# A change to a kernel

A Trainium2 kernel in raw Bass. Each change is traced through the code before it is run; then its result is given, and at the end why.

## The inputs

From the reference program:

~~~python
D_MODEL = 1024
BATCH = 1
SEQ = 1024
DEPTH = 1
CTX_LEN = 256
GRID_W = 64
N_MOD = 6
EPS = 1e-6
GLA_HEADS = 4
GLA_DK = 64
GLA_DV = 128
GLA_LR = 16
GLA_TAU = 16.0
GLA_CHUNK = 64
ML_HEADS = 4
ML_DH = 128
ML_CHUNK = 64
CONV_K = 3
N_GROUPS = 4
EXP_PER_GROUP = 8
N_EXPERTS = N_GROUPS * EXP_PER_GROUP
TOP_K = 2
D_EXPERT = 512
MOE_BLOCK = 128
GLA_QK_W = GLA_HEADS * GLA_DK
GLA_V_W = GLA_HEADS * GLA_DV
ML_W = ML_HEADS * ML_DH
MIX_W = GLA_V_W + ML_W
IN_SPLITS = (GLA_QK_W, GLA_QK_W, GLA_V_W, GLA_V_W, 2 * GLA_LR, 2 * ML_W, ML_W, ML_W, 2 * ML_HEADS, 2 * ML_HEADS)
IN_W = sum(IN_SPLITS)
MIX_WIDTH = 512
N_BRANCH = 4
MLA_HEADS = 8
QK_NOPE = 64
QK_ROPE = 32
V_HEAD = 64
Q_LORA = 384
KV_LORA = 256
ROPE_THETA = 10000.0
Q_BLOCK = 128
POOL_WINDOWS = (2, 4, 8, 16)
POOL_GROUP = MIX_WIDTH // 4
SSD_HEADS = 8
SSD_HEADDIM = 64
SSD_GROUPS = 2
SSD_STATE = 64
SSD_CHUNK = 128
CONV_WIDTH = 4
SSD_XBC = SSD_HEADS * SSD_HEADDIM + 2 * SSD_GROUPS * SSD_STATE
LRU_BLOCKS = 8
def setup_inputs(seed=0):
    out = dict(first_inputs(seed))
    for name, value in second_inputs(seed + 1).items():
        if name != "x":
            out[name + "_2"] = value
    return out
def setup_inputs(seed=0):
    import zlib
    import numpy as np
    out = dict(_drawn_inputs(seed))
    spreads = {}
    factors = {'ml_conv_b': 8.0,
     'ml_i_b': 8.0,
     'ml_norm_g': 3.014,
     'router_group_b': 3.49,
     'router_expert_b': 4.253,
     'q_norm_2': 8.0,
     'kv_norm_2': 8.0,
     'ssd_conv_b_2': 48.168,
     'ssd_d_2': 39.336,
     'lru_conv_b_2': 12.986,
     'lru_b_a_2': 200.0,
     'lru_b_i_2': 64.0,
     'g_ple_2': 200.0,
     'pool_scale_2': 5.961,
     'ssd_dt_bias_2': 64.0,
     'ssd_a_log_2': 8.0,
     'ssd_norm_2': 8.0,
     'lru_w_a_2': 2.925,
     'g_mlp_2': 3.628}
    for name, (base, spread) in spreads.items():
        noise = np.random.default_rng([zlib.crc32(name.encode()), seed]).standard_normal(out[name].shape)
        drawn = base * np.exp(spread * noise) if base else spread * noise
        out[name] = __import__('jax').numpy.asarray(drawn.astype(out[name].dtype))
    for name, factor in factors.items():
        out[name] = (out[name] * factor).astype(out[name].dtype)
    return out
~~~

## The kernel

This version passes the check below. Parts that the changes do not touch are left out, as marked.

~~~python
import math
from contextlib import ExitStack
import numpy as np
import concourse.bass as bass
from concourse import mybir
F32 = mybir.dt.float32
I32 = mybir.dt.int32
F32R = mybir.dt.float32r
U32 = mybir.dt.uint32
ALU = mybir.AluOpType
ACT = mybir.ActivationFunctionType
AX = mybir.AxisListType
P = 128
# ... lines 14 to 18 left out
CH = 128
NCC, NCX = CTX // CH, SEQ // CH
NCH = NCC + NCX
# ... lines 22 to 24 left out
NE, NG, EG, DE = 32, 4, 8, 512
# ... lines 26 to 37 left out
    def sb(self, name, shape, dt=F32):
        return self.stack.enter_context(self.nc.sbuf_tensor(f"{self.name}_{name}", shape, dt))
    def ps(self, name, shape=(P, BANK)):
# ... lines 41 to 49 left out
    def then(self, ins):
        ins.then_inc(self.sem, 1)
        self.n = self.n + 1
        self.eng.wait_ge(self.sem, self.n)
# ... lines 54 to 95 left out
ML_H, ML_D = 4, 128
# ... lines 97 to 101 left out
class Head:
# ... lines 103 to 112 left out
        self.pm, self.ps, self.slab = banks[0], banks[1:4], banks[4:8]
# ... lines 114 to 132 left out
    def scalar(self, act):
        S = self.nc.scalar
        act.wait_ge(self.c_in, 48)
        S.activation(self.cs[:], self.cs[:], ACT.Silu).then_inc(self.silu, 1)
        for i, (a, m) in enumerate(self.ARRIVALS):
            act.wait_ge(self.x_in[i], 16)
            for k in range(KD):
# ... lines 140 to 142 left out
                S.activation(self.sq[k % 2][:, 0:m] if k else self.acc[:, a:a + m], self.x[:, k, a:a + m], ACT.Square).then_inc(self.squared, 1)
        for i, (a, m) in enumerate(self.ARRIVALS):
            act.wait_ge(self.meant, i + 1)
            S.activation(self.rs[:, a:a + m], self.rs[:, a:a + m], ACT.Sqrt).then_inc(self.rooted, 1)
# ... lines 147 to 154 left out
    def tensor(self, pe):
        pe.wait_ge(self.silu, 1)
        mm_ = self.nc.tensor.matmul
        for n in range(2 * self.SLABS):
            if n in (1, 2, 3):
                a, m = self.ARRIVALS[n - 1]
                pe.wait_ge(self.gathered, (KD - 1) * n)
                mm_(self.ps[n - 1][:, 0:m], self.C["ones"][:], self.acc[:, a:a + m], start=True, stop=True).then_inc(self.summed, 1)
# ... lines 163 to 172 left out
    def vector(self, dve):
        V, st = self.nc.vector, Steps(dve, self.own)
        gain, shift, mod = self.gain, self.shift, self.mod
        for i, (a, m) in enumerate(self.ARRIVALS):
            for k in range(1, KD):
                dve.wait_ge(self.squared, i * KD + k + 1)
# ... lines 179 to 184 left out
        for i, (a, m) in enumerate(self.ARRIVALS):
            dve.wait_ge(self.rooted, i + 1)
            V.reciprocal(self.rs[:, a:a + m], self.rs[:, a:a + m]).then_inc(self.inverted, 1)
            dve.wait_ge(self.inverted, i + 1)
            for k in range(KD):
                V.tensor_tensor(self.x[:, k, a:a + m], self.x[:, k, a:a + m], self.rs[:, a:a + m], ALU.mult).then_inc(self.scaled, 1)
# ... lines 191 to 197 left out
        dve.wait_ge(self.scaled, 3 * KD)
# ... lines 199 to 228 left out
class Inputs:
    def __init__(self, nc, s, A, R, hh, hl, banks):
# ... lines 231 to 236 left out
        self.filled, self.begun, self.taken, self.rounded, self.turned, self.placed = (
            s.sem("z_" + n) for n in ("filled", "begun", "taken", "rounded", "turned", "placed"))
        self.w_in, self.split, self.used, self.stored = s.sems("w_in", 2), s.sems("split", 2), s.sems("used", 2), s.sems("z_stored", 3)
        self.made = self.moved = 0
        self.first = len(self.pieces) - sum(map(sum, MEMORY_FILLS))
        self.bank = [i % 3 if i < self.first else i % 2 for i in range(len(self.pieces))]
# ... lines 243 to 269 left out
    def multiply(self, pe, count=1):
        for i in range(self.made, min(self.made + count, len(self.pieces))):
# ... lines 272 to 283 left out
            mm.then_inc(self.used[j] if last else self.begun, 1)
# ... lines 285 to 312 left out
    def arrived(self, eng, i):
# ... lines 314 to 316 left out
        else:
            eng.wait_ge(self.begun, sum(not p[3] for p in self.pieces[:i + 1]))
    def take(self, act, count, to=None):
        S = self.nc.scalar
# ... lines 321 to 366 left out
        self.stored = s.sems("e_stored", 3)
# ... lines 368 to 414 left out
class GridConv:
    TILES, QUERIES, ROWS = 8, 4, SEQ // GRID_W
    def __init__(self, nc, s, q, A, R, w, b):
# ... lines 418 to 421 left out
        self.consts, self.zeroed, self.summed, self.own, self.gated, self.stored = (
            s.sem("c_" + n) for n in ("consts", "zeroed", "summed", "own", "gated", "stored"))
# ... lines 424 to 440 left out
        V, j, rows = self.nc.vector, n % 2, self.ROWS
        st = Steps(dve, self.own, self.steps)
# ... lines 443 to 458 left out
    def gate(self, act, n):
        act.wait_ge(self.summed, n + 1)
        cut = slice(0 if n >= self.QUERIES else CTX, TOT)
        self.nc.scalar.activation(self.out[:, cut], self.out[:, cut], ACT.Silu, bias=self.b[:, n:n + 1]).then_inc(self.gated, 1)
        act.wait_ge(self.gated, n + 1)
        act.dma_start(self.R["mqk"][n][:, cut], self.out[:, cut]).then_inc(self.stored, 16)
class Linear:
# ... lines 466 to 502 left out
    def gates_vector(self, dve, C):
        V, st = self.nc.vector, Steps(dve, self.own)
# ... lines 505 to 509 left out
        for n in range(4):
# ... lines 511 to 528 left out
            first, rest = (slice(0, NCC), slice(NCC, NCH)) if d == 0 else (slice(NCC - 1, None, -1), slice(NCH - 1, NCC - 1, -1))
# ... lines 530 to 544 left out
        S, u = self.nc.scalar, self.u
# ... lines 546 to 550 left out
        S, g, u, f = self.nc.scalar, self.g, self.u, self.f
# ... lines 552 to 570 left out
    def step_tensor(self, pe, n, fills):
        mm_, pa, pk, pst = self.nc.tensor.matmul, self.pa, self.pk, self.pst
# ... lines 573 to 588 left out
        if i >= 0:
            pe.wait_ge(self.masked, i * 2 + 2)
# ... lines 591 to 604 left out
    def step_vector(self, dve, n, between):
        V = self.nc.vector
        st = Steps(dve, self.own, self.done + 3 * n)
        i = n - NCC
        factor = lambda f, rows=slice(0, P): self.fac[rows, n, :, :, f].rearrange("p d t -> p (d t)").unsqueeze(2)
        if i >= 0:
# ... lines 611 to 613 left out
            for d in range(2):
                V.copy_predicated(self.att[:, :, d], self.C["keep"][:, d].unsqueeze(1).unsqueeze(1).broadcast_to([P, 2, 2, CH]),
                                  self.pa[:, :, d * 2 * CH:(d + 1) * 2 * CH].rearrange("p b (h t) -> p b h t", t=CH)).then_inc(self.masked, 1)
# ... lines 617 to 649 left out
class Memory:
    W = ML_D + 1
    def __init__(self, nc, s, q, A, R, Z, banks, C, earlier):
        self.nc, self.A, self.R, self.Z, self.C, self.earlier = nc, A, R, Z, C, earlier
# ... lines 654 to 671 left out
        self.rows_up, self.args, self.exps, self.qk_done, self.kt_done, self.q_in, self.weighed, self.kw_done, self.gave, self.arg_own, self.stored = (
            s.sems("m_" + n, 2) for n in ("rows_up", "args", "exps", "qk_done", "kt_done", "q_in", "weighed", "kw_done", "gave", "arg_own", "stored"))
# ... lines 674 to 684 left out
        V, st = self.nc.vector, Steps(dve, self.own)
# ... lines 686 to 718 left out
        S = self.nc.scalar
# ... lines 720 to 725 left out
        S = self.nc.scalar
# ... lines 727 to 743 left out
    def tensor(self, pe, fills):
        mm_, Z, H = self.nc.tensor.matmul, self.Z, ML_H
# ... lines 746 to 749 left out
        pe.wait_ge(Z.taken, Z.first)
# ... lines 751 to 792 left out
        S, Z = self.nc.scalar, self.Z
# ... lines 794 to 812 left out
    def vector(self, dve):
        V, H, W = self.nc.vector, ML_H, self.W
        heads = lambda x: x.rearrange("p (h t) -> p h t", h=H)
        three = lambda x: x[:, 0:3 * W].rearrange("p (h t) -> p h t", t=W)
        both = lambda x: x[:, 0:2 * W].rearrange("p (d t) -> p d t", t=W)
        wide = lambda x, w=CH: x.unsqueeze(2).broadcast_to([P, x.shape[1], w])
# ... lines 819 to 823 left out
        st = Steps(dve, self.own, self.steps)
        dve.wait_ge(self.in_, 32)
        for n in range(NCH):
# ... lines 827 to 841 left out
            for d in range(2):
                e = n if i < 0 else i * 3 + NCC
                if i >= 0:
# ... lines 845 to 848 left out
                    V.scalar_tensor_tensor(self.arg[d][:], heads(self.Q[d][:]), scale, self.arg[d][:], ALU.mult, ALU.mult).then_inc(self.weighed[d], 1)
                dve.wait_ge(self.exps[d], e + (1 if i < 0 else 3))
                dve.wait_ge(self.kt_done[d], n + 1)
                V.scalar_tensor_tensor(self.kw[d][:], heads(self.X[d][:]), scale, wide(self.kd[:, d, 0]), ALU.mult, ALU.mult).then_inc(self.kw_done[d], 1)
# ... lines 853 to 855 left out
            for d in range(2):
                V.tensor_tensor(self.state[:, d], self.state[:, d], wide(self.kd[:, d, 1], W), ALU.mult).then_inc(self.decayed, 1)
            if i >= 0:
# ... lines 859 to 866 left out
                for d in range(2):
                    if i:
                        dve.wait_ge(self.stored[d], 16 * i)
                    V.tensor_tensor(self.o[:, d, 0:3], three(self.Q[d])[:, :, 0:ML_D], wide(self.den[:, d, 0:3]), ALU.mult).then_inc(self.given, 1)
                V.tensor_tensor(self.o[:, :, 3], both(self.EQ)[:, :, 0:ML_D], wide(self.den[:, :, 3]), ALU.mult).then_inc(self.given, 1)
# ... lines 872 to 886 left out
def first_scans(nc, A, R, mod, C):
    with Stage(nc, "zs") as s:
# ... lines 889 to 902 left out
        with nc.Block() as block:
            @block.sync
            def _(sp):
                def first():
# ... lines 907 to 1023 left out
class Bridge:
    H, NO, NW, NB, NT, NU = 8, 3, 3, 2, 3, 2 * KD
# ... lines 1026 to 1040 left out
        self.L, self.em, self.top = s.sb("L", [P, NCX, NG + NE]), s.sb("em", [P, NCX, NE]), s.sb("top", [P, NCX, 8])
        self.topi, self.topf = s.sb("topi", [P, NCX, 8], U32), s.sb("topf", [P, NCX, 2])
        self.hot, self.both, self.cum = s.sb("hot", [P, NCX, 2, NE]), s.sb("both", [P, NCX, NE]), s.sb("cum", [P, NCX, NE])
# ... lines 1044 to 1052 left out
        self.ids, self.first, self.tokf = s.sb("ids", [P, NE]), s.sb("first", [P, NG]), s.sb("tokf", [P, NCX])
# ... lines 1054 to 1077 left out
    def load(self, sp):
# ... lines 1079 to 1085 left out
        def gates(c):
            if c:
                sp.wait_ge(self.gated, 4)
# ... lines 1089 to 1179 left out
    def tensor(self, pe):
        T, C, mod = self.nc.tensor, self.C, self.mod
        E = NG + NE
        def turn(c):
            pe.wait_ge(self.normed, c + 1)
            if c >= 2:
                pe.wait_ge(self.gated, c - 1)
# ... lines 1187 to 1291 left out
    def scalar(self, act):
        S = self.nc.scalar
        def square(c):
            act.wait_ge(self.added, c + 1)
            S.activation(self.out[c % self.NO][:, 1], self.out[c % self.NO][:, 0], ACT.Square).then_inc(self.squared, 1)
# ... lines 1297 to 1304 left out
        def root(c):
            act.wait_ge(self.meant, c + 1)
            S.activation(self.ss[:, c], self.ss[:, c], ACT.Sqrt).then_inc(self.rooted, 1)
        def round_(c):
            act.wait_ge(self.gated, c + 1)
# ... lines 1310 to 1319 left out
        def squared(u):
# ... lines 1321 to 1419 left out
    def vector(self, dve):
        V, mod, H = self.nc.vector, self.mod, self.H
        st = Steps(dve, self.own)
        heads = lambda x: x.rearrange("p (h e) -> p h e", h=H)
# ... lines 1424 to 1434 left out
        def add(c):
            o = self.out[c % self.NO]
            dve.wait_ge(self.o_in[c], 32)
            V.tensor_tensor(o[:, 0], o[:, 0], o[:, 1], ALU.add).then_inc(self.added, 1)
        def reduce(c):
            dve.wait_ge(self.squared, c + 1)
            V.tensor_reduce(self.ss[:, c], heads(self.out[c % self.NO][:, 1]), AX.X, ALU.add).then_inc(self.reduced, 1)
            dve.wait_ge(self.reduced, c + 1)
            V.tensor_scalar(self.ss[:, c], self.ss[:, c], 1.0 / CH, EPS, ALU.mult, ALU.add).then_inc(self.meant, 1)
        def norm(c):
            dve.wait_ge(self.rooted, c + 1)
# ... lines 1446 to 1449 left out
            V.tensor_tensor(heads(self.y[c % 2][:]), heads(self.out[c % self.NO][:, 0]), self.ss[:, c].unsqueeze(2).broadcast_to([P, H, CH]), ALU.mult).then_inc(self.normed, 1)
        def gate(c):
# ... lines 1452 to 1456 left out
            V.tensor_tensor(self.t[c % 2][:], self.pt[c % 2][:].rearrange("p b (n t) -> p (b n) t", t=CH), self.gate[:, :, c % 4 * CH:(c % 4 + 1) * CH], ALU.mult).then_inc(self.gated, 1)
# ... lines 1458 to 1478 left out
        def logits(c):
# ... lines 1480 to 1482 left out
            for j in range(4):
                V.scalar_tensor_tensor(self.L[:, 4 * c + j, :], self.sm[:, 64 * (j + 1):64 * (j + 1) + NG + NE], self.rc[:, 4 * c + j:4 * c + j + 1], self.rb[:], ALU.mult, ALU.add).then_inc(self.l_done, 1)
            dve.wait_ge(self.l_done, 4 * c + 4)
        def choose(c):
# ... lines 1487 to 1489 left out
            wide = lambda x, n=NG: x.unsqueeze(2).broadcast_to([P, 4, n])
# ... lines 1491 to 1521 left out
        def soften(c):
            s = slice(4 * c, 4 * c + 4)
            V.tensor_tensor(self.e5[:, s, NG], self.top[:, s, 1], self.top[:, s, 0], ALU.subtract).then_inc(self.parted, 1)
            V.tensor_tensor(self.e5[:, s, 0:NG], self.L[:, s, 0:NG], self.gm[:, s].unsqueeze(2).broadcast_to([P, 4, NG]), ALU.subtract).then_inc(self.parted, 1)
# ... lines 1526 to 1662 left out
def experts(nc, A, R, C, B):
    U = 4 * D
    with Stage(nc, "ex") as s:
# ... lines 1666 to 1672 left out
        px, py, pg, pu, pt = s.ps("px", [P, 2 * BANK]), s.ps("py", [P, 2 * BANK]), s.ps("pg"), s.ps("pu"), s.ps("pt")
        carry = s.sb("carry", [P, 1])
        idx_in, scattered, stored = s.sem("idx_in"), s.sem("scattered"), s.sems("stored", 2)
# ... lines 1676 to 1679 left out
        with nc.Block() as block:
# ... lines 1681 to 1683 left out
            def _(sp):
# ... lines 1685 to 1688 left out
                first = sp.value_load(owner[0:1, 1:2], min_val=0, max_val=NE - 1)
# ... lines 1690 to 1885 left out
SH, SHD, SDN = 8, 64, 64
# ... lines 1887 to 1890 left out
class Join:
    NR = 3
    def __init__(self, nc, s, q, A, R, C, high, rest, gains, banks):
# ... lines 1894 to 1902 left out
        self.ps, self.pr, self.pf = banks[4], (banks[7], banks[2]), banks[0:2]
        self.got, self.x_in = s.sems("j_got", self.NR), s.sems("j_x_in", 4)
        (self.g_in, self.own, self.weighed, self.mixed, self.turned, self.added, self.squared, self.summed, self.meant, self.rooted, self.inverted, self.spread, self.scaled,
         self.h_high, self.ended, self.stored) = (s.sem("j_" + n) for n in (
             "g_in", "own", "weighed", "mixed", "turned", "added", "squared", "summed", "meant", "rooted", "inverted", "spread", "scaled", "h_high", "ended", "stored"))
# ... lines 1908 to 1950 left out
    def vector(self, dve):
        V, st = self.nc.vector, Steps(dve, self.own)
# ... lines 1953 to 1962 left out
        def add(t):
# ... lines 1964 to 1966 left out
            for k in range(KD):
                xs = self.x[:, k, at(t)]
                V.scalar_tensor_tensor(xs, self.pt[t % 2][k // 4][:, k % 4 * P:(k % 4 + 1) * P], self.mod[:, 5 * KD + k, 0:1], xs, ALU.mult, ALU.add).then_inc(self.added, 1)
        def mean(c):
# ... lines 1971 to 1977 left out
            dve.wait_ge(self.rooted, c + 1)
            V.reciprocal(v2, v).then_inc(self.inverted, 1)
        def scale(c, k):
            if c == 0 and k == 0:
                dve.wait_ge(self.added, KD * 4)
# ... lines 1983 to 1985 left out
            V.scalar_tensor_tensor(self.hy[k % 4][:], self.x[:, k, self.cut(c)], self.gg[:, k:k + 1], self.pr[c][:], ALU.mult, ALU.mult).then_inc(self.scaled, 1)
# ... lines 1987 to 2022 left out
    def scalar(self, act):
        S = self.nc.scalar
# ... lines 2025 to 2029 left out
        def square(t):
            act.wait_ge(self.added, KD * (t + 1))
            if t >= 2:
                act.wait_ge(self.summed, t - 1)
            S.activation(self.sq[t % 2][:].rearrange("p (k t) -> p k t", t=P), self.x[:, :, t * P:(t + 1) * P], ACT.Square).then_inc(self.squared, 1)
        def root(c):
            act.wait_ge(self.meant, 3 * c + 3)
            S.activation(self.v[:, 4 * c:4 * c + 4], self.v[:, 4 * c:4 * c + 4], ACT.Sqrt).then_inc(self.rooted, 1)
        def round_(c, k):
            act.wait_ge(self.scaled, c * KD + k + 1)
# ... lines 2040 to 2058 left out
    def tensor(self, pe, unit):
        T, C = self.nc.tensor, self.C
        def turn(t):
            pe.wait_ge(self.mixed, t + 1)
            if t >= 2:
                pe.wait_ge(self.added, KD * (t - 1))
# ... lines 2065 to 2067 left out
        def sums(t):
            pe.wait_ge(self.squared, t + 1)
# ... lines 2070 to 2099 left out
        pe.wait_ge(self.added, KD * NCX)
# ... lines 2101 to 2105 left out
class Projection:
    def __init__(self, nc, s, A, R, h, banks):
# ... lines 2108 to 2110 left out
        self.begun, self.taken, self.stored = s.sem("begun"), s.sem("u_taken"), s.sems("u_stored", 2)
# ... lines 2112 to 2129 left out
    def unit(self, pe, *ms):
# ... lines 2131 to 2135 left out
        for k in range(KD):
            for m in ms:
# ... lines 2138 to 2143 left out
                if k == KD - 1:
                    mm.then_inc(self.W.used[n % 2] if c else self.begun, 1)
# ... lines 2146 to 2150 left out
    def take(self, act, count=1):
        for m in range(self.moved, min(self.moved + count, self.total)):
# ... lines 2153 to 2155 left out
            else:
                act.wait_ge(self.begun, n + 1)
# ... lines 2158 to 2179 left out
        V, st, cosf, sinf = self.nc.vector, Steps(dve, self.own), self.cos, self.sin
# ... lines 2181 to 2201 left out
class Recurrence:
    FIRST, NEXT = 6, (4, 4, 4, 2)
    def __init__(self, nc, s, q, A, R, F, banks):
        self.nc, self.A, self.R, self.F, self.ps = nc, A, R, F, banks
# ... lines 2206 to 2211 left out
        (self.got, self.convd, self.summed, self.gated, self.ready, self.own, self.stored, self.done, self.act_own, self.gelued) = (
            s.sem("l_" + n) for n in ("got", "convd", "summed", "gated", "ready", "own", "stored", "done", "act_own", "gelued"))
# ... lines 2214 to 2227 left out
    def vector(self, dve, between):
        V, st = self.nc.vector, Steps(dve, self.own)
# ... lines 2230 to 2244 left out
        for n in range(4):
            xc, r, it = self.xc[n % 2], self.r[n % 2], self.it[n % 2]
            dve.wait_ge(self.gated, 4 * n + 4)
# ... lines 2248 to 2261 left out
    def tensor(self, pe):
        self.F.multiply(pe, self.FIRST)
        for n in range(4):
            pe.wait_ge(self.convd, n + 1)
            if n:
                pe.wait_ge(self.gated, 4 * n)
# ... lines 2268 to 2271 left out
    def scalar(self, act, between):
        S, a, t, sp8 = self.nc.scalar, self.a, self.t, self.sp8
# ... lines 2274 to 2278 left out
        for n in range(4):
            r, it = self.r[n % 2], self.it[n % 2]
            for c in range(4):
                act.wait_ge(self.summed, 4 * n + c + 1)
                dst, b = (r, self.ba) if c < 2 else (it, self.bi)
                S.activation(dst[:, c % 2 * BANK:(c % 2 + 1) * BANK], self.ps[c][:], ACT.Sigmoid, bias=b[:, n:n + 1]).then_inc(self.gated, 1)
# ... lines 2285 to 2306 left out
        self.nc, self.A, self.R, self.F, self.ps, self.buf = nc, A, R, F, banks, buf
# ... lines 2308 to 2312 left out
        self.stored = s.sems("p_stored", 2)
# ... lines 2314 to 2323 left out
        V, st, pad = self.nc.vector, Steps(dve, self.own), PAD
# ... lines 2325 to 2353 left out
                self.nc.scalar.activation(self.d[g % 2][:, c * BANK:(c + 1) * BANK], self.ps[2 * (g % 2) + c][:], ACT.Copy, scale=self.sc[:, g:g + 1]).then_inc(self.moved, 1)
            self.F.take(act, 1)
            act.wait_ge(self.moved, 2 * g + 2)
            act.dma_start(self.R["y"][4 + g], self.d[g % 2][:]).then_inc(self.stored[g % 2], 16)
    def over(self, eng):
        for j in range(2):
            eng.wait_ge(self.stored[j], 32)
class StateSpace:
    def __init__(self, nc, s, q, A, R, F, banks, C, earlier):
        self.nc, self.A, self.R, self.F, self.ps, self.C, self.earlier = nc, A, R, F, banks, C, earlier
        self.xo = q.sb("xo", [P, 6, SEQ])
        self.xt, self.y, self.bt = q.sb("xt", [P, NCK, SH * SHD]), q.sb("y", [P, NCK, SH * SHD]), q.sb("bt", [P, NCK, P])
        self.dt, self.a, self.acs, self.tot, self.eacs, self.back, self.u = (q.sb(n, [P, NCK, SH]) for n in ("dt", "a", "acs", "tot", "eacs", "back", "u"))
        self.incl, self.al, self.bi, self.d8 = q.sb("incl", [P, P]), q.sb("al", [P, SH]), q.sb("bi", [P, SH]), q.sb("d8", [P, SH])
        self.cw, self.cb, self.gn, self.ms = q.sb("cw", [P, 6, 4]), q.sb("cb", [P, 6]), q.sb("gn", [P, 4]), q.sb("ms", [P, NCK])
        self.yT = self.xo
        with Stage(nc, q.name + "a") as f:
# ... lines 2371 to 2377 stand in the diff
         self.scaled, self.o_turned, self.o_moved, self.stored, self.first, self.begun) = (s.sem("s_" + n) for n in (
             "got", "x_in", "dt_in", "z_in", "own", "convd", "silu", "turned", "moved", "d_turned", "ready", "exped", "summed", "rowed", "lready", "lexped",
             "masked", "xb_done", "y_done", "z_silu", "z_turned", "gated", "squared", "rooted", "scaled", "o_turned", "o_moved", "stored", "first", "begun"))
    def load(self, sp, n):
        if n == U_XBC:
            for e in self.earlier:
                e.over(sp)
            for p_, q_ in ((self.cw[:], self.A["ssd_conv_w"]), (self.cb[:], self.A["ssd_conv_b"]), (self.gn[:], self.A["ssd_norm"]),
                           (self.al[:], self.A["ssd_a_log"].broadcast_to([P, SH])), (self.bi[:], self.A["ssd_dt_bias"].broadcast_to([P, SH])),
                           (self.d8[:], self.A["ssd_d"].broadcast_to([P, SH]))):
                sp.dma_start(p_, q_).then_inc(self.got, 16)
        if U_XBC <= n < U_XBC + 6:
            self.F.landed(sp, n)
            sp.wait_ge(self.x_in, 16 * (n - U_XBC))
            sp.dma_start(self.x[n - U_XBC][:, 3:], self.R["u"][n]).then_inc(self.x_in, 16)
        if n == U_KR:
            self.F.landed(sp, n)
            sp.dma_start(self.dtr[:], self.R["u"][n, NOPE + ROPE:NOPE + ROPE + SH, :]).then_inc(self.dt_in, 16)
        if U_Z <= n < U_Z + 4:
            self.F.landed(sp, n)
            sp.wait_ge(self.convd, 6)
            sp.wait_ge(self.d_turned, 1)
            sp.dma_start(self.z[:, n - U_Z, :], self.R["u"][n]).then_inc(self.z_in, 16)
    def vector(self, dve):
        V, C = self.nc.vector, self.C
        st = Steps(dve, self.own)
        heads = lambda x: x.rearrange("p (h d) -> p h d", h=SH)
        wide = lambda x: x.unsqueeze(2).broadcast_to([P, SH, SHD])
        over = lambda x: x[:].unsqueeze(1).broadcast_to([P, NCK, SH])
# ... lines 2407 to 2411 left out
        st.then(V.tensor_tensor(self.incl[:], C["earlier"][:], C["ident"][:], ALU.add))
# ... lines 2413 to 2415 left out
            conv_causal(V, st, self.xo[:, n, :], self.x[n], lambda i: self.cw[:, n, i:i + 1]).then_inc(self.convd, 1)
        dve.wait_ge(self.d_turned, 1)
        st.then(V.tensor_tensor(self.dt[:], self.ps[4][:, 0:NCK * SH].rearrange("p (c h) -> p c h", h=SH), over(self.bi), ALU.add))
        V.scalar_tensor_tensor(self.u[:], self.dt[:], -1.0, self.dt[:], ALU.mult, ALU.min).then_inc(self.ready, 1)
        dve.wait_ge(self.exped, 3)
        st.then(V.scalar_tensor_tensor(self.dt[:], self.dt[:], 0.0, self.u[:], ALU.max, ALU.add))
        V.scalar_tensor_tensor(self.a[:], self.dt[:], -1.0, over(self.al), ALU.mult, ALU.mult).then_inc(self.ready, 1)
        dve.wait_ge(self.summed, 1)
        st.then(V.tensor_copy(flat(self.acs), self.ps[4][:, 0:NCK * SH]))
        st.then(V.tensor_copy(flat(self.tot), self.ps[4][:, BANK // 2:BANK // 2 + NCK * SH]))
        V.tensor_tensor(self.back[:], self.tot[:], self.acs[:], ALU.subtract).then_inc(self.ready, 1)
        def differences(i):
            dve.wait_ge(self.rowed, i + 1)
            st.then(V.tensor_tensor(self.L[i % 2][:, 0:4], self.ps[0][:].rearrange("p (h t) -> p h t", h=4), self.acs[:, i, 0:4].unsqueeze(2).broadcast_to([P, 4, P]), ALU.subtract))
            st.then(V.tensor_tensor(self.L[i % 2][:, 4:8], self.ps[1][:].rearrange("p (h t) -> p h t", h=4), self.acs[:, i, 4:8].unsqueeze(2).broadcast_to([P, 4, P]), ALU.subtract))
            V.tensor_tensor(self.L[i % 2][:], self.L[i % 2][:], C["cut"][:, 0:1, :].broadcast_to([P, SH, P]), ALU.min).then_inc(self.lready, 1)
# ... lines 2432 to 2452 stand in the diff
        for i in range(NCK):
            dve.wait_ge(self.z_turned, i + 1)
            V.tensor_tensor(self.y[:, i], self.y[:, i], self.ps[i % 2][:], ALU.mult).then_inc(self.gated, 1)
        dve.wait_ge(self.squared, NCK)
        V.tensor_scalar(self.ms[:], self.ms[:], 1.0 / (SH * SHD), EPS, ALU.mult, ALU.add).then_inc(self.gated, 1)
        dve.wait_ge(self.rooted, 1)
        st.then(V.reciprocal(self.ms[:], self.ms[:]))
        for i in range(NCK):
            V.tensor_scalar(self.y[:, i], self.y[:, i], self.ms[:, i:i + 1], None, ALU.mult).then_inc(self.scaled, 1)
    def tensor(self, pe):
        mm_, ps, C = self.nc.tensor.matmul, self.ps, self.C
        turn = self.nc.tensor.transpose
        self.F.multiply(pe, 10)
        for e in self.earlier:
            e.over(pe)
        pe.wait_ge(self.got, 96)
        pe.wait_ge(self.dt_in, 16)
        for c in range(NCK):
            mm = turn(ps[4][:, c * SH:(c + 1) * SH], self.dtr[:, c * P:(c + 1) * P], C["ident"][0:SH, 0:SH])
        mm.then_inc(self.d_turned, 1)
        self.F.multiply(pe, 2)
        pe.wait_ge(self.ready, 2)
        mm_(ps[4][:, 0:NCK * SH], self.incl[:], self.a[:].rearrange("p c h -> p (c h)"), start=True, stop=True)
        mm_(ps[4][:, BANK // 2:BANK // 2 + NCK * SH], C["ones"][:], self.a[:].rearrange("p c h -> p (c h)"), start=True, stop=True).then_inc(self.summed, 1)
        pe.wait_ge(self.silu, 6)
        for i in range(NCK):
            if i >= 2:
                pe.wait_ge(self.moved, i - 1)
            for n in range(4):
                turn(ps[i % 2][:, n * P:(n + 1) * P], self.xo[:, n, i * P:(i + 1) * P], C["ident"][:])
            mm = turn(ps[2 + i % 2][:, 0:P], self.xo[:, 4, i * P:(i + 1) * P], C["ident"][:])
            mm.then_inc(self.turned, 1)
            if i % 4 == 3:
                self.F.multiply(pe, 1)
        def rows(i):
            r = [slice(0, 64), slice(64, P)]
            mm_(ps[2][:, 0:P], self.xo[r[0], 4, i * P:(i + 1) * P], self.xo[r[0], 5, i * P:(i + 1) * P], start=True, stop=True).then_inc(self.first, 1)
            for h in range(SH):
                mm_(ps[h // 4][:, h % 4 * P:(h % 4 + 1) * P], self.a[:, i, h:h + 1].broadcast_to([P, P]), self.incl[:], start=True, stop=True)
            pe.wait_ge(self.first, i + 1)
            mm_(ps[2][:, P:2 * P], self.xo[r[1], 4, i * P:(i + 1) * P], self.xo[r[1], 5, i * P:(i + 1) * P], start=True, stop=True).then_inc(self.rowed, 1)
        pe.wait_ge(self.moved, NCK)
        rows(0)
        for i in range(NCK):
            pe.wait_ge(self.y_done, i)
            pe.wait_ge(self.xb_done, i + 1)
            r = [slice(0, 64), slice(64, P)]
            mm_(ps[3][:, 0:256], self.xo[r[0], 5, i * P:(i + 1) * P], self.S[r[0], 0:256], start=True, stop=True).then_inc(self.begun, 1)
            mm_(ps[4][:], self.bt[:, i], self.xb[:], start=True, stop=True).then_inc(self.summed, 1)
            pe.wait_ge(self.begun, i + 1)
            mm_(ps[3][:, 256:512], self.xo[r[1], 5, i * P:(i + 1) * P], self.S[r[1], 256:512], start=True, stop=True).then_inc(self.summed, 1)
            self.F.multiply(pe, 1)
            pe.wait_ge(self.masked, 2 * i + 2)
            if i + 1 < NCK:
# ... lines 2507 to 2513 stand in the diff
        for i in range(NCK):
            if i >= 2:
                pe.wait_ge(self.gated, i - 1)
            for n in range(4):
                mm = turn(ps[i % 2][:, n * P:(n + 1) * P], self.z[:, n, i * P:(i + 1) * P], C["ident"][:])
            mm.then_inc(self.z_turned, 1)
        self.F.multiply(pe, 3)
        for i in range(NCK):
            pe.wait_ge(self.scaled, i + 1)
            if i >= 2:
                pe.wait_ge(self.o_moved, i - 1)
            for n in range(4):
                mm = turn(ps[2 + i % 2][:, n * P:(n + 1) * P], self.y[:, i, n * P:(n + 1) * P], C["ident"][:])
            mm.then_inc(self.o_turned, 1)
            if i % 4 == 3:
                self.F.multiply(pe, 1)
    def scalar(self, act):
        S, ps = self.nc.scalar, self.ps
# ... lines 2532 to 2544 left out
        for i in range(NCK):
            act.wait_ge(self.turned, i + 1)
            S.activation(self.xt[:, i], ps[i % 2][:], ACT.Copy)
# ... lines 2548 to 2551 left out
        S.activation(self.eacs[:], self.acs[:], ACT.Exp).then_inc(self.exped, 1)
        S.activation(self.back[:], self.back[:], ACT.Exp).then_inc(self.exped, 1)
        S.activation(self.tot[:], self.tot[:], ACT.Exp).then_inc(self.exped, 1)
        for i in range(NCK):
            act.wait_ge(self.lready, i + 1)
            S.activation(self.L[i % 2][:], self.L[i % 2][:], ACT.Exp).then_inc(self.lexped, 1)
            self.F.take(act, 1)
        act.wait_ge(self.z_in, 64)
        for n in range(4):
            S.activation(self.z[:, n, :], self.z[:, n, :], ACT.Silu).then_inc(self.z_silu, 1)
        self.F.take(act, 1)
        for i in range(NCK):
            act.wait_ge(self.gated, i + 1)
            S.activation(self.M[:].rearrange("p h t -> p (h t)")[:, i % 2 * BANK:(i % 2 + 1) * BANK], self.y[:, i], ACT.Square, accum_out=self.ms[:, i:i + 1]).then_inc(self.squared, 1)
            if i % 2:
                act.wait_ge(self.squared, i + 1)
        self.F.take(act, 3)
        act.wait_ge(self.gated, NCK + 1)
        S.activation(self.ms[:], self.ms[:], ACT.Sqrt).then_inc(self.rooted, 1)
        for i in range(NCK):
            act.wait_ge(self.o_turned, i + 1)
            for n in range(4):
                ins = S.activation(self.yT[:, n, i * P:(i + 1) * P], ps[2 + i % 2][:, n * P:(n + 1) * P], ACT.Copy, scale=self.gn[:, n:n + 1])
            ins.then_inc(self.o_moved, 1)
            if i % 4 == 3:
                self.F.take(act, 1)
        act.wait_ge(self.o_moved, NCK)
# ... lines 2579 to 2581 left out
class Attention:
    QB = SEQ // P
    SCALE = (NOPE + ROPE) ** -0.5
    def __init__(self, nc, s, q, A, R, F, banks, C, rope, earlier):
        self.nc, self.A, self.R, self.F, self.ps, self.C, self.rope, self.earlier = nc, A, R, F, banks, C, rope, earlier
# ... lines 2587 to 2596 left out
        (self.got, self.w_in, self.squared, self.meaned, self.meant, self.rooted, self.normed, self.own, self.q_made, self.q_moved, self.swapped, self.turned_q,
         self.rotated, self.k_made, self.k_done, self.v_made, self.v_moved, self.scored, self.maxed, self.exped, self.turned, self.moved, self.summed,
         self.taken, self.o_turned, self.o_moved, self.stored) = (s.sem("a_" + n) for n in (
             "got", "w_in", "squared", "meaned", "meant", "rooted", "normed", "own", "q_made", "q_moved", "swapped", "turned_q", "rotated", "k_made", "k_done",
             "v_made", "v_moved", "scored", "maxed", "exped", "turned", "moved", "summed", "taken", "o_turned", "o_moved", "stored"))
        self.NT = [-(-(b + 1) // 4) for b in range(self.QB)]
        self.T0 = [sum(self.NT[x % self.QB] for x in range(n)) for n in range(MH * self.QB + 1)]
    def tensor(self, pe):
        mm_, ps, C, turn, F = self.nc.tensor.matmul, self.ps, self.C, self.nc.tensor.transpose, self.F
        F.multiply(pe, 4)
        for c in range(2):
            for n in range(5):
                pe.wait_ge(self.squared, c * 5 + n + 1)
                mm_(ps[c if n < 3 else 2 + c][:], C["ones"][:], self.sq[:, (c * 5 + n) % 2 * BANK:((c * 5 + n) % 2 + 1) * BANK],
# ... lines 2611 to 2614 left out
        def query(h):
            pe.wait_ge(self.w_in, 32 * (h + 1))
            for c in range(2):
                for n in range(3):
                    mm = mm_(ps[c][:], self.wq[h % 2][:, n * P:(n + 1) * P], self.cq[:, n, c * BANK:(c + 1) * BANK], start=n == 0, stop=n == 2)
                mm.then_inc(self.q_made, 1)
        def swap(src):
            for c in range(2):
                mm = mm_(ps[2 + c][:], self.rope.swap[:], src[:, c * BANK:(c + 1) * BANK], start=True, stop=True)
            mm.then_inc(self.turned_q, 1)
        def key(h):
            for c in range(2):
                for n in range(2):
                    mm = mm_(ps[c][:], self.wk[h % 2][:, n * P:(n + 1) * P], self.ckv[:, n, c * BANK:(c + 1) * BANK], start=n == 0, stop=n == 1)
                mm.then_inc(self.k_made, 1)
        def score(n):
            h, b = divmod(n, self.QB)
            w = (b + 1) * P
            for x, (a, m) in enumerate(chunks_of(w)):
                mm = mm_(ps[x][:, 0:m], self.q[h % 2][:, b * P:(b + 1) * P], self.k[h % 2][:, a:a + m], start=True, stop=True)
            mm.then_inc(self.scored, 1)
        def pair(p):
# ... lines 2637 to 2639 left out
            mm.then_inc(self.o_turned, 1)
# ... lines 2641 to 2644 left out
        for c in range(self.QB):
            if c >= 2:
                pe.wait_ge(self.v_moved, c - 1)
            for n in range(2):
                mm = mm_(ps[c % 2][:], self.ckv[:, n, c * P:(c + 1) * P], self.wv[:, n, :], start=n == 0, stop=n == 1)
# ... lines 2650 to 2660 left out
        for n in range(MH * self.QB):
# ... lines 2662 to 2665 left out
            pe.wait_ge(self.o_moved, h // 2 * 2)
# ... lines 2667 to 2679 left out
            for x in range(b + 1):
                mm = mm_(ps[4][:, n % 2 * P:n % 2 * P + VH], self.pT[n % 2][:, x * P:(x + 1) * P], self.v[:, x, h * VH:(h + 1) * VH], start=x == 0, stop=x == b)
# ... lines 2682 to 2695 left out
    def scalar(self, act):
        S, ps, F = self.nc.scalar, self.ps, self.F
# ... lines 2698 to 2711 left out
        for c in range(2):
            for n in range(5):
# ... lines 2714 to 2717 left out
                S.activation(self.sq[:, m % 2 * BANK:(m % 2 + 1) * BANK], src[:, c * BANK:(c + 1) * BANK], ACT.Square).then_inc(self.squared, 1)
        for w in range(2):
            act.wait_ge(self.meant, 2 * w + 2)
            S.activation(self.rs[w][:], self.rs[w][:], ACT.Sqrt).then_inc(self.rooted, 1)
# ... lines 2722 to 2736 left out
        def pair(p):
            act.wait_ge(self.o_turned, p + 1)
            if p:
                act.wait_ge(self.stored, 16 * p)
            for x in range(2):
                S.activation(self.yT[:, x * BANK:(x + 1) * BANK], ps[2 + x][:], ACT.Copy).then_inc(self.o_moved, 1)
            act.wait_ge(self.o_moved, 2 * p + 2)
# ... lines 2744 to 2768 left out
    def vector(self, dve):
        V, ps, st = self.nc.vector, self.ps, Steps(dve, self.own)
# ... lines 2771 to 2774 left out
        for w, (src, kt, gain) in enumerate(((self.cq, 3, self.gq), (self.ckv, 2, self.gkv))):
            dve.wait_ge(self.rooted, w + 1)
# ... lines 2777 to 2811 left out
        for n in range(MH * self.QB):
# ... lines 2813 to 2823 left out
            if h % 2 == 0 and p >= 2:
                dve.wait_ge(self.o_turned, p - 1)
# ... lines 2826 to 2904 left out
def merge(nc, A, R, high, rest):
    with Stage(nc, "me") as s:
# ... lines 2907 to 2912 left out
        ps = [s.ps(f"p{j}", [P, 2 * BANK]) for j in range(4)]
        y_in, y_high, y_low, g_in, gated, summed, weighed, added, rounded, left = (
            s.sem("y_in"), s.sem("y_high"), s.sem("y_low"), s.sems("g_in", 4), *(s.sem(n) for n in ("gated", "summed", "weighed", "added", "acc_rounded", "left")))
        total = 4 * KD
        with nc.Block() as block:
# ... lines 2918 to 2955 left out
            def _(act):
# ... lines 2957 to 2961 left out
                for n in range(total):
                    act.wait_ge(g_in[n % 4], 16 * (n // 4 + 1))
                    nc.scalar.activation(g[n % 4][:], g[n % 4][:], ACT.Sigmoid).then_inc(gated, 1)
                    if n % KD == 5 and n + KD < total:
                        halve(n // KD + 1)
                    if n >= total - KD + 1:
                        k = n - (total - KD) - 1
                        act.wait_ge(added, total - 2 * KD + k + 1)
                        nc.scalar.activation(high[:, k], acc[:, k], ACT.Copy).then_inc(rounded, 1)
                act.wait_ge(added, total - KD)
                nc.scalar.activation(high[:, KD - 1], acc[:, KD - 1], ACT.Copy).then_inc(rounded, 1)
            @block.vector
            def _(dve):
# ... lines 2975 to 2983 left out
                for n in range(total):
                    b, i, k = n // KD, n // 2, n % KD
                    dve.wait_ge(gated, n + 1)
# ... lines 2987 to 2992 left out
                    else:
                        dve.wait_ge(weighed, KD)
                        if n > KD:
                            dve.wait_ge(added, n - KD)
                        V.tensor_tensor(t[:], g[n % 4][:], ps[n % 4][:], ALU.mult).then_inc(weighed, 1)
                        dve.wait_ge(weighed, n + 1)
                        V.tensor_tensor(acc[:, k], acc[:, k], t[:], ALU.add).then_inc(added, 1)
# ... lines 3000 to 3014 left out
class Tail:
    NB, NW, NHID, NPW = 6, 3, KD + 1, 8
    WO, UP, DOWN, GATE, EMB = range(5)
    def __init__(self, nc, s, A, R, C, out, high, rest, gains):
# ... lines 3019 to 3035 left out
        (self.rounded, self.split, self.used, self.relu, self.hid_sq, self.hid_high, self.hid_low, self.added, self.gated,
         self.weighed, self.squared, self.gathered, self.sums, self.meant, self.rooted, self.inverted, self.scaled, self.h_high, self.h_low, self.final,
         self.stored) = (s.sem(n) for n in (
             "w_rounded", "w_split", "used", "relu", "hid_sq", "hid_high", "hid_low", "added", "gated",
             "weighed", "squared", "gathered", "sums", "meant", "rooted", "inverted", "scaled", "h_high", "h_low", "final", "stored"))
# ... lines 3041 to 3062 left out
    def steps(self, u):
        for j, at in enumerate(self.last[:5]):
            if j in (0, 1, 2) and at + 2 <= u < at + 10:
                per = 2 if j == 0 else 1
                first = (u - at - 2) * per
                return j, range(min(first, KD), min(first + per, KD))
            if j >= 3 and at + 2 <= u and self.units[u][0] == self.EMB and self.rank[u] - KD * (j - 3) < 4:
                first = 2 * (self.rank[u] - KD * (j - 3))
# ... lines 3071 to 3099 left out
    def tensor(self, pe):
        for u, (kind, c, q, n) in enumerate(self.units):
# ... lines 3102 to 3105 left out
            if i >= self.NB:
# ... lines 3107 to 3109 left out
                elif self.units[v][0] == self.GATE:
                    pe.wait_ge(self.gated, self.rank[v] + 1)
                else:
                    pe.wait_ge(self.added, self.adds[v] + 1)
# ... lines 3114 to 3136 left out
    def scalar(self, act):
        S = self.nc.scalar
# ... lines 3139 to 3141 left out
        def root(j):
            act.wait_ge(self.meant, j + 1)
            S.activation(self.rs[:], self.rs[:], ACT.Sqrt).then_inc(self.rooted, 1)
        for u in range(self.NW):
            high(u)
        for u, (kind, c, q, n) in enumerate(self.units):
# ... lines 3148 to 3155 left out
            if kind == self.GATE:
                i = self.rank[u]
                if i >= 2:
                    act.wait_ge(self.added, 2 * KD + 8 * KD + i - 1)
                S.activation(self.sg[i % 2][:], b[:], ACT.Sigmoid).then_inc(self.gated, 1)
# ... lines 3161 to 3165 left out
            for j in range(6):
                if self.units[self.last[j]][:3] == (kind, c, q):
                    act.wait_ge(self.added, self.adds[u] + 1)
                    if n >= 2:
                        act.wait_ge(self.gathered, (KD - 1) * j + n - 2 if n > 2 else (KD - 1) * j)
                    S.activation(self.sq[n % 2][:] if n else self.acc[:], self.x[:, n, cut], ACT.Square).then_inc(self.squared, 1)
# ... lines 3172 to 3174 left out
            for k in ks:
                if j < 4:
                    act.wait_ge(self.scaled, j * KD + k + 1)
                    S.activation(self.h[0][:, k, j % 2 * BANK:(j % 2 + 1) * BANK], self.y[k % 2][:], ACT.Copy).then_inc(self.h_high, 1)
        root(5)
    def vector(self, dve):
        V = self.nc.vector
        def gather(j, n):
            dve.wait_ge(self.squared, KD * j + n + 1)
# ... lines 3184 to 3186 left out
        def mean(j):
            dve.wait_ge(self.sums, j + 1)
            if j:
                dve.wait_ge(self.scaled, min(j, 4) * KD)
# ... lines 3191 to 3193 left out
            dve.wait_ge(self.rooted, j + 1)
            V.reciprocal(self.rs[:], self.rs[:]).then_inc(self.inverted, 1)
        def scale(j, k):
# ... lines 3197 to 3204 left out
            V.scalar_tensor_tensor(self.y[k % 2][:], at, gain, self.rs[:], ALU.mult, ALU.mult).then_inc(self.scaled, 1)
# ... lines 3206 to 3213 left out
        for u, (kind, c, q, n) in enumerate(self.units):
# ... lines 3215 to 3223 left out
            if kind in (self.WO, self.DOWN):
                dve.wait_ge(self.used, self.place[u] + 1)
                dve.wait_ge(self.added, self.adds[u])
                V.tensor_tensor(at, at, b[:], ALU.add).then_inc(self.added, 1)
            if kind == self.EMB:
                dve.wait_ge(self.p_in[i % self.NPW], 16 * (i // self.NPW + 1))
                dve.wait_ge(self.gated, i + 1)
                V.tensor_tensor(self.sg[i % 2][:], self.sg[i % 2][:], self.pw[i % self.NPW][:], ALU.mult).then_inc(self.weighed, 1)
                dve.wait_ge(self.weighed, i + 1)
                dve.wait_ge(self.added, self.adds[u])
                V.tensor_tensor(at, at, self.sg[i % 2][:], ALU.add).then_inc(self.added, 1)
# ... lines 3235 to 3398 left out
~~~

## The check

Each version is built for the chip and then run in the instruction-level simulator with its race detector on. The run must end, and the outputs must be finite and agree with the reference within bounds. A version can fail by a data race, a semaphore race, a deadlock, NaN or inf, wrong values, a read of memory that it has not written, or a refusal by the build. The simulator fills memory that was never written with NaN and refuses most reads of bytes that still belong to an earlier tile.

## Change 1, to the kernel above

~~~diff
--- before.py
+++ after.py
@@ -2371,7 +2371,8 @@
             self.dtr, self.x = f.sb("dtr", [SH, SEQ]), [f.sb(f"x{j}", [P, 3 + SEQ]) for j in range(6)]
         with Stage(nc, q.name + "b") as f:
             self.L, self.M = [f.sb(f"L{j}", [P, SH, P]) for j in range(2)], f.sb("M", [P, SH, P])
-            self.xdt, self.xb, self.S, self.t = (f.sb(n, [P, SH * SHD]) for n in ("xdt", "xb", "S", "t"))
+            self.xdt = [f.sb(f"xdt{j}", [P, SH * SHD]) for j in range(2)]
+            self.xb, self.S = (f.sb(n, [P, SH * SHD]) for n in ("xb", "S"))
             self.z = f.sb("z", [P, 4, SEQ])
         (self.got, self.x_in, self.dt_in, self.z_in, self.own, self.convd, self.silu, self.turned, self.moved, self.d_turned, self.ready, self.exped, self.summed,
          self.rowed, self.lready, self.lexped, self.masked, self.xb_done, self.y_done, self.z_silu, self.z_turned, self.gated, self.squared, self.rooted,
@@ -2432,21 +2433,27 @@
         dve.wait_ge(self.exped, 6)
         dve.wait_ge(self.moved, NCK)
         st.then(V.memset(self.S[:], 0.0))
+        def inputs(i):
+            xdt = self.xdt[i % 2]
+            st.then(V.tensor_tensor(heads(xdt[:]), heads(self.xt[:, i]), wide(self.dt[:, i]), ALU.mult))
+            V.tensor_tensor(heads(self.xb[:]), heads(xdt[:]), wide(self.back[:, i]), ALU.mult).then_inc(self.xb_done, 1)
+            st.then(V.tensor_tensor(heads(self.y[:, i]), heads(self.xt[:, i]), wide(self.d8[:]), ALU.mult))
+        inputs(0)
         differences(0)
         for i in range(NCK):
-            st.then(V.tensor_tensor(heads(self.xdt[:]), heads(self.xt[:, i]), wide(self.dt[:, i]), ALU.mult))
-            V.tensor_tensor(heads(self.xb[:]), heads(self.xdt[:]), wide(self.back[:, i]), ALU.mult).then_inc(self.xb_done, 1)
-            st.then(V.tensor_tensor(heads(self.t[:]), heads(self.xt[:, i]), wide(self.d8[:]), ALU.mult))
             dve.wait_ge(self.lexped, i + 1)
             for g in range(2):
                 V.tensor_tensor(self.M[:, 4 * g:4 * g + 4, :], self.L[i % 2][:, 4 * g:4 * g + 4, :],
                                 self.ps[2][:, g * P:(g + 1) * P].unsqueeze(1).broadcast_to([P, 4, P]), ALU.mult).then_inc(self.masked, 1)
             dve.wait_ge(self.summed, 1 + 3 * i + 2)
-            st.then(V.tensor_tensor(heads(self.y[:, i]), heads(self.ps[3][:]), wide(self.eacs[:, i]), ALU.mult))
-            st.then(V.tensor_tensor(self.y[:, i], self.y[:, i], self.t[:], ALU.add))
+            dve.wait_ge(self.masked, 2 * i + 2)
+            passed = self.L[i % 2][:, 0:4].rearrange("p h t -> p (h t)")
+            st.then(V.tensor_tensor(heads(passed), heads(self.ps[3][:]), wide(self.eacs[:, i]), ALU.mult))
+            st.then(V.tensor_tensor(self.y[:, i], self.y[:, i], passed, ALU.add))
             st.then(V.tensor_tensor(heads(self.S[:]), heads(self.S[:]), wide(self.tot[:, i]), ALU.mult))
             V.tensor_tensor(self.S[:], self.S[:], self.ps[4][:], ALU.add).then_inc(self.y_done, 1)
             if i + 1 < NCK:
+                inputs(i + 1)
                 differences(i + 1)
             dve.wait_ge(self.summed, 1 + 3 * i + 3)
             st.then(V.tensor_tensor(self.y[:, i], self.y[:, i], self.ps[3][:], ALU.add))
@@ -2507,7 +2514,7 @@
                 rows(i + 1)
             pe.wait_ge(self.y_done, i + 1)
             for h in range(SH):
-                mm = mm_(ps[3][:, h * SHD:(h + 1) * SHD], self.M[:, h, :], self.xdt[:, h * SHD:(h + 1) * SHD], start=True, stop=True)
+                mm = mm_(ps[3][:, h * SHD:(h + 1) * SHD], self.M[:, h, :], self.xdt[i % 2][:, h * SHD:(h + 1) * SHD], start=True, stop=True)
             mm.then_inc(self.summed, 1)
         self.F.multiply(pe, 1)
         pe.wait_ge(self.z_silu, 4)
~~~

### Trace

1. The diff, hunk by hunk.
 - Allocation: `xdt` becomes two buffers `xdt0`, `xdt1`. `t` is dropped. `xb` and `S` keep one buffer each.
 - DVE prologue: a new `inputs(i)` writes `xdt[i % 2]`, `xb` (incrementing `xb_done`) and `y[:, i]` (= xt·d8). `inputs(0)` runs before `differences(0)`.
 - DVE loop body: the three input instructions leave the top of the loop. A wait `masked >= 2*i+2` is added. `passed`, a view of `L[i % 2][:, 0:4]`, takes the `ps[3]·eacs` product that `y` took before, and is then added to `y`.
 - DVE loop tail: `inputs(i + 1)` runs after the `y_done` increment and before `differences(i + 1)`, so before the last add from `ps[3]`.
 - PE: the M product reads `self.xdt[i % 2]`.

2. Space and shapes. The old four tiles were [P, 512] (`xdt`, `xb`, `S`, `t`). The new four are `xdt0`, `xdt1`, `xb`, `S`. The sum does not change. `passed` is [P, 4, 128] flattened to 512 contiguous columns, and `heads` makes it [P, 8, 64], matching `heads(self.ps[3][:])`. Each instruction has at most one PSUM input, and the operands are legal for DVE.

3. Is `L[i % 2]` free when `passed` is written? ACT's Exp on it is complete at `lexped >= i+1`. Its DVE readers are the two masked multiplies, which bring `masked` to 2i+2, and the added wait covers both. For i=0 that is masked=2. The next writer of the same slot is `differences(i+2)`, one iteration later on DVE and behind a `st.then` wait. No other engine reads L after Exp, so the reuse is ordered.

4. Is `xdt[(i+1) % 2]` free when `inputs(i+1)` writes it? Its last reader is PE's M product of iteration i-1, which ends with summed = 1+3(i-1)+3. DVE waited for that value at the end of iteration i-1. With i=1, slot 0 is rewritten after summed >= 4, and PE's product 0 gave 4. `inputs(1)` writes slot 1, which is new. PE reads `xdt[i % 2]` after `xb_done >= i+1`. The xdt write finished in `st.then` before the xb instruction was issued, so the data is there.

5. Is `xb` free? PE reads it in `mm_(ps[4][:], self.bt[:, i], self.xb[:]...)`, whose increment makes summed 1+3i+1. DVE has waited for `1 + 3 * i + 2` before `inputs(i+1)`. PE matmuls complete in program order, so the read is over.

6. S and `y`. PE's iteration i+1 reads S after `y_done >= i+1`, incremented by the S add itself. At i=0, the memset sits behind `st.then` before `xb_done` reaches 1. `y[:, i+1]` is written by `inputs(i+1)` and touched by DVE only, with `st` waits between the steps. `eacs`, `back` and `tot` are covered by `exped >= 6`, and `xt` by `moved >= NCK`.

7. M. DVE rewrites M at iteration i+1, after its wait for summed 1+3i+3, which PE gives after reading M of iteration i. That wait is still in the loop before the masked multiplies of i+1.

8. PSUM banks 0, 1, 2, 4. `rows(i+1)` runs after `masked >= 2i+2`. By then `differences(i)` has read banks 0 and 1, and both masked multiplies have read bank 2. Bank 4 is rewritten at i+1 after `y_done >= i+1`, which follows its read. These hold.

9. PSUM bank 3: what lets PE overwrite it? It has two uses per iteration.
 - First use: `ps[3][:, 0:256]` and `[256:512]` from S, read by the `passed` instruction. The M product then overwrites the bank after `y_done >= i+1`, which comes after that read's `st.then`. This is ordered.
 - Second use: the M product gives summed 1+3i+3, and DVE reads it in `st.then(V.tensor_tensor(self.y[:, i], self.y[:, i], self.ps[3][:], ALU.add))`. The next writer is `mm_(ps[3][:, 0:256], ...)` of iteration i+1, behind `pe.wait_ge(self.y_done, i)` and `pe.wait_ge(self.xb_done, i + 1)` with i+1 in place of i, so y_done >= i+1 and xb_done >= i+2.
 In the old code xb_done i+2 was issued at the top of DVE's iteration i+1, after the `st.then` of the last add, so it also protected bank 3.

10. The new order with i=0. DVE waits summed >= 3, writes `passed`, updates y and S (y_done=1), then `inputs(1)` gives xb_done=2, then `differences(1)` waits rowed >= 2, and only then does DVE wait summed >= 4 and read `ps[3]`. PE, after masked >= 2, runs `rows(1)`, waits y_done >= 1, issues the eight M products (summed=4), and enters i=1. There y_done >= 1 is met, and xb_done >= 2 is met or soon will be, without the read having happened. PE then writes `ps[3][:, 0:256]`. Only summed=4 precedes DVE's read, and it also precedes PE's write, so nothing orders the two.

11. Does another wait on PE close it? `pe.wait_ge(self.begun, i + 1)` counts PE's own increment. `F.multiply(pe, 1)` in iteration i stands before the M product, and that of i+1 stands after both bank 3 writes. `masked >= 2i+4` also comes after them. The diff prints the end of the DVE body and the PE stretch from `rows(i + 1)` through the loop end, so no unseen line lies between. The middle trip i=3 is the same: summed=13 starts both the read and PE's next write, with xb_done=5 already given. The last trip i=NCK-1 has no next PE iteration there. The bank also sees TensorE write and VectorE read together, which the Trainium skill's PSUM page calls a collision that hardware does not arbitrate.

12. Deadlock: `differences(i+1)` waits for rowed i+2, given by `rows(i+1)` after masked 2i+2, which DVE has already issued. PE's M product needs y_done i+1, also already issued. No cycle is formed. The semaphore counts still match, with one `xb_done` per i, eight or fewer being drawn from one engine.

13. Weighing: allocation, L reuse, xdt slots, xb and M are ordered. The bank 3 write of iteration i+1 against the DVE read of iteration i has lost its ordering from i=0 on. Wrong values would be the consequence of the same fault, met later at the comparison. The forecast is that the race detector stops on `ps[3]`.

Verdict before the run: it fails with a data race (chance of passing: 4 in 100).

### Result

The version failed with a data race.

~~~text
PsumBankConflict: PSUM bank conflict (core 0): DVE READ(m_b3) and the earlier PE WRITE(m_b3) both use PSUM bank 3, partitions 0-31, and nothing orders them: the earlier instruction is PE instruction #7833 and engine DVE is only synchronized with PE instructions through #7832.
Prior Instruction I-10590 :  PE Matmult wait:S[m_s_xb_done]>=2 out=[dt.float32@m_b3_set:[[512, 128], [1, 256]]] in=[dt.float32@sdb_S_set:[[512, 64], [1, 256]], dt.float32@sd_xo_set+5248:[[6144, 64], [1, 128]]] start_tensor_calc=True stop_tensor_calc=True tile_size=(64, 128) tile_position=(0, 0)  update:S[m_s_begun]++1
Current Instruction I-15637 : DVE TensorTensor wait:S[m_s_summed]>=4 out=[dt.float32@sd_y_set:[[4096, 128], [1, 512]]] in=[dt.float32@sd_y_set:[[4096, 128], [1, 512]], dt.float32@m_b3_set:[[512, 128], [1, 512]]] op=AluOpType.add  update:S[m_s_own]++1
~~~

## Trying a fix

Step 10 found this fault. PE #7833, the `ps[3][:, 0:256]` write behind `xb_done >= 2`, is iteration 1. The DVE read of `m_b3` behind `summed >= 4` is iteration 0's last add; DVE is synchronized with PE only through #7832.

~~~diff
--- before.py
+++ after.py
@@ -2457,5 +2457,6 @@
                 differences(i + 1)
             dve.wait_ge(self.summed, 1 + 3 * i + 3)
-            st.then(V.tensor_tensor(self.y[:, i], self.y[:, i], self.ps[3][:], ALU.add))
+            V.tensor_tensor(self.y[:, i], self.y[:, i], self.ps[3][:], ALU.add).then_inc(self.y_done, 1)
+            dve.wait_ge(self.y_done, 2 * i + 2)
         for i in range(NCK):
             dve.wait_ge(self.z_turned, i + 1)
@@ -2502,5 +2503,5 @@
         rows(0)
         for i in range(NCK):
-            pe.wait_ge(self.y_done, i)
+            pe.wait_ge(self.y_done, 2 * i)
             pe.wait_ge(self.xb_done, i + 1)
             r = [slice(0, 64), slice(64, P)]
@@ -2513,5 +2514,5 @@
             if i + 1 < NCK:
                 rows(i + 1)
-            pe.wait_ge(self.y_done, i + 1)
+            pe.wait_ge(self.y_done, 2 * i + 1)
             for h in range(SH):
                 mm = mm_(ps[3][:, h * SHD:(h + 1) * SHD], self.M[:, h, :], self.xdt[i % 2][:, h * SHD:(h + 1) * SHD], start=True, stop=True)
~~~

`y_done` now rises twice per iteration: 2i+1 after the S add, 2i+2 after the last `ps[3]` read. PE's next bank 3 write waits for the latter, while `inputs(i + 1)` stays early. DVE keeps a wait for `y`. No cycle forms, because `rows(i + 1)` and the M product precede that wait on PE. The risk is a left-out line that also counts `y_done`; that is unlikely. Chance of passing: 92 in 100.

The patched version passed the check.

The run confirms that the patched order passes the check; it was not run on a chip. The patch cures the fault: bank 3 is rewritten only after the last add has read it. All of change 1 stays, and the overlap given up is the unsafe one, with PE's later matmuls queued behind that write as before. That no left-out line counts `y_done` was a guess; the pass agrees with it. The printed code shows no other place to mend.

## Why change 1 failed

An overwrite of a bank must be ordered, directly or through other waits, after the last read of the old data has completed. Before the change, the `xb_done` increment stood at the top of DVE's next trip, behind the `st.then` of the last add, so it also meant that bank 3 had been read.

A chip would be exposed too: an early write could also replace the product not yet added.

The trace in hindsight. Step 6 says too much of `y`: only DVE touches it in the loop shown, but afterwards ACT squares it behind `gated` and PE transposes it behind `scaled`. The verdict does not rest on that. Steps 9 and 10 decided it: they hold that `xb_done` had guarded bank 3 in the old order, and that the new order lets PE write before DVE reads. The result settles the pair and the first trip. The patched version keeps the L reuse, the two xdt slots and the early xb, and its simulator pass agrees with steps 3 to 5. The later wrong values named in step 13 were not seen, since the detector stopped first.

To carry over. When an instruction that increments a semaphore is hoisted above other accesses, list every buffer and PSUM bank that the waiter on that semaphore then overwrites or reads. Check that each earlier access that conflicts is still complete before the increment, or is ordered before the waiter's access in another way.
